# A change to a kernel

A Trainium2 kernel in raw Bass. Each change is traced through the code before it is run; then its result is given, and at the end why.

## The reference

~~~python
import math
import jax, jax.numpy as jnp
from jax import lax
import numpy as np
D_MODEL = 1024
BATCH = 1
SEQ = 1024
DEPTH = 2
N_MIXERS = 2
N_HEADS = 8
HEAD_DIM = 64
V_DIM = 2 * HEAD_DIM
Q_BLOCK = 128
ROPE_THETA = 10000.0
CONV_WIDTH = 3
D_FF = 2816
RMS_EPS = 1e-5
N_ATTN_LAYERS = (DEPTH + N_MIXERS - 1) // N_MIXERS
N_CONV_LAYERS = (DEPTH + N_MIXERS - 2) // N_MIXERS
kernel_name = 'hybrid_diffattn_shortconv_encoder'
def rms_norm(x, g):
    xf = x.astype(jnp.float32)
    y = xf * lax.rsqrt(jnp.mean(xf * xf, axis=-1, keepdims=True) + RMS_EPS)
    return (y * g.astype(jnp.float32)).astype(x.dtype)
def dwconv3(x, w):
    xp = jnp.pad(x, ((0, 0), (1, 1), (0, 0)))
    return xp[:, :-2] * w[0] + xp[:, 1:-1] * w[1] + xp[:, 2:] * w[2]
def rotary_cos_sin(positions, dim):
    inv_freq = ROPE_THETA ** (-jnp.arange(0, dim, 2, dtype=jnp.float32) / dim)
    ang = positions.astype(jnp.float32)[..., None] * inv_freq
    return jnp.cos(ang), jnp.sin(ang)
def apply_rotary(x, cos, sin):
    x1, x2 = jnp.split(x.astype(jnp.float32), 2, axis=-1)
    c = cos[:, :, None, :]
    s = sin[:, :, None, :]
    return jnp.concatenate([x1 * c - x2 * s, x2 * c + x1 * s], axis=-1).astype(x.dtype)
def diff_attention(h, positions, w_qkv, lq1, lk1, lq2, lk2, subln_g, w_o, lambda_init):
    B, S, _ = h.shape
    q, k, v = jnp.split(h @ w_qkv, 3, axis=-1)
    q = q.reshape(B, S, 2 * N_HEADS, HEAD_DIM)
    k = k.reshape(B, S, 2 * N_HEADS, HEAD_DIM)
    v = v.reshape(B, S, N_HEADS, V_DIM)
    cos, sin = rotary_cos_sin(positions, HEAD_DIM)
    q = apply_rotary(q, cos, sin) * (HEAD_DIM ** -0.5)
    k = apply_rotary(k, cos, sin)
    q = q.reshape(B, S, N_HEADS, 2, HEAD_DIM)
    k = k.reshape(B, S, N_HEADS, 2, HEAD_DIM)
    lq1f, lk1f = lq1.astype(jnp.float32), lk1.astype(jnp.float32)
    lq2f, lk2f = lq2.astype(jnp.float32), lk2.astype(jnp.float32)
    lam = jnp.exp(jnp.sum(lq1f * lk1f)) - jnp.exp(jnp.sum(lq2f * lk2f)) + lambda_init
    nb = S // Q_BLOCK
    qb = q.reshape(B, nb, Q_BLOCK, N_HEADS, 2, HEAD_DIM).transpose(1, 0, 2, 3, 4, 5)
    def attend(q_blk):
        s = jnp.einsum('bqhcd,bkhcd->bhcqk', q_blk, k, preferred_element_type=jnp.float32)
        p = jax.nn.softmax(s, axis=-1)
        a = p[:, :, 0] - lam * p[:, :, 1]
        return jnp.einsum('bhqk,bkhe->bqhe', a.astype(v.dtype), v)
    o = lax.map(attend, qb)
    o = o.transpose(1, 0, 2, 3, 4).reshape(B, S, N_HEADS, V_DIM)
    o = rms_norm(o, subln_g) * (1.0 - lambda_init)
    return o.reshape(B, S, N_HEADS * V_DIM) @ w_o
def short_conv_mixer(h, w_in, conv_w, w_out):
    b, c, u = jnp.split(h @ w_in, 3, axis=-1)
    return (b * dwconv3(c * u, conv_w)) @ w_out
def conv_ffn(h, w_up, conv_w, conv_b, w_down):
    u = dwconv3(h @ w_up, conv_w) + conv_b
    gate, val = jnp.split(u, 2, axis=-1)
    return (jax.nn.silu(gate) * val) @ w_down
def setup_inputs(seed: int = 0) -> dict:
    key = jax.random.key(seed)
    ks = jax.random.split(key, 24)
    def nrm(k, shape, scale):
        return jax.random.normal(k, shape, dtype=jnp.float32) * scale
    NA, NC, L = N_ATTN_LAYERS, N_CONV_LAYERS, DEPTH
    x = nrm(ks[0], (BATCH, SEQ, D_MODEL), 1.0)
    positions = jnp.broadcast_to(jnp.arange(SEQ, dtype=jnp.int32), (BATCH, SEQ))
    return {
        'x': x,
        'positions': positions,
        'attn_norm_g': 1.0 + nrm(ks[1], (NA, D_MODEL), 0.02),
        'attn_w_qkv': nrm(ks[2], (NA, D_MODEL, 3 * D_MODEL), D_MODEL ** -0.5),
        'attn_lambda_q1': nrm(ks[3], (NA, HEAD_DIM), 0.1),
        'attn_lambda_k1': nrm(ks[4], (NA, HEAD_DIM), 0.1),
        'attn_lambda_q2': nrm(ks[5], (NA, HEAD_DIM), 0.1),
        'attn_lambda_k2': nrm(ks[6], (NA, HEAD_DIM), 0.1),
        'attn_subln_g': 1.0 + nrm(ks[7], (NA, V_DIM), 0.02),
        'attn_w_o': nrm(ks[8], (NA, D_MODEL, D_MODEL), D_MODEL ** -0.5),
        'conv_norm_g': 1.0 + nrm(ks[9], (NC, D_MODEL), 0.02),
        'conv_w_in': nrm(ks[10], (NC, D_MODEL, 3 * D_MODEL), D_MODEL ** -0.5),
        'conv_w': nrm(ks[11], (NC, CONV_WIDTH, D_MODEL), CONV_WIDTH ** -0.5),
        'conv_w_out': nrm(ks[12], (NC, D_MODEL, D_MODEL), D_MODEL ** -0.5),
        'ffn_norm_g': 1.0 + nrm(ks[13], (L, D_MODEL), 0.02),
        'ffn_w_up': nrm(ks[14], (L, D_MODEL, 2 * D_FF), D_MODEL ** -0.5),
        'ffn_conv_w': nrm(ks[15], (L, CONV_WIDTH, 2 * D_FF), CONV_WIDTH ** -0.5),
        'ffn_conv_b': nrm(ks[16], (L, 2 * D_FF), 0.02),
        'ffn_w_down': nrm(ks[17], (L, D_FF, D_MODEL), D_FF ** -0.5),
        'final_norm_g': 1.0 + nrm(ks[18], (D_MODEL,), 0.02),
    }
def reference(x, positions, attn_norm_g, attn_w_qkv, attn_lambda_q1, attn_lambda_k1, attn_lambda_q2, attn_lambda_k2, attn_subln_g, attn_w_o, conv_norm_g, conv_w_in, conv_w, conv_w_out, ffn_norm_g, ffn_w_up, ffn_conv_w, ffn_conv_b, ffn_w_down, final_norm_g):
    for i in range(DEPTH):
        if i % N_MIXERS == 0:
            a = i // N_MIXERS
            lambda_init = 0.8 - 0.6 * math.exp(-0.3 * i)
            h = rms_norm(x, attn_norm_g[a])
            x = x + diff_attention(h, positions, attn_w_qkv[a], attn_lambda_q1[a], attn_lambda_k1[a],
                                   attn_lambda_q2[a], attn_lambda_k2[a], attn_subln_g[a], attn_w_o[a],
                                   lambda_init)
        else:
            c = i // N_MIXERS
            h = rms_norm(x, conv_norm_g[c])
            x = x + short_conv_mixer(h, conv_w_in[c], conv_w[c], conv_w_out[c])
        h = rms_norm(x, ffn_norm_g[i])
        x = x + conv_ffn(h, ffn_w_up[i], ffn_conv_w[i], ffn_conv_b[i], ffn_w_down[i])
    return rms_norm(x, final_norm_g)
_drawn_inputs = setup_inputs
def setup_inputs(seed=0):
    import zlib
    import numpy as np
    out = dict(_drawn_inputs(seed))
    spreads = {}
    factors = {'attn_lambda_q2': 35.789,
     'attn_subln_g': 2.86,
     'conv_norm_g': 2.721,
     'ffn_norm_g': 2.842,
     'ffn_conv_b': 2.929,
     'final_norm_g': 8.422}
    for name, (base, spread) in spreads.items():
        noise = np.random.default_rng([zlib.crc32(name.encode()), seed]).standard_normal(out[name].shape)
        drawn = base * np.exp(spread * noise) if base else spread * noise
        out[name] = __import__('jax').numpy.asarray(drawn.astype(out[name].dtype))
    for name, factor in factors.items():
        out[name] = (out[name] * factor).astype(out[name].dtype)
    return out
~~~

## The kernel

This version passes the check below. Parts that the changes do not touch are left out, as marked.

~~~python
from contextlib import ExitStack
import numpy as np
import concourse.bass as bass
from concourse import mybir
F32 = mybir.dt.float32
F32R = mybir.dt.float32r
I32 = mybir.dt.int32
ALU = mybir.AluOpType
ACT = mybir.ActivationFunctionType
AX_X = mybir.AxisListType.X
P = 128
D = 1024
S = 1024
KT = D // P
HALF = 512
# ... lines 16 to 18 left out
HEADS = 8
HD = 64
VD = 2 * HD
QT = S // P
EPS = 1e-5
# ... lines 24 to 36 left out
T_QKV = 0
T_WO = T_QKV + 3 * HEADS
# ... lines 39 to 43 left out
def wait(eng, sem, value):
    if isinstance(value, int) and value <= 0:
        return
    eng.wait_ge(sem, value)
def build(nc, x_in, positions, weights, params_in, consts_in, lams_in, out):
    ctx = ExitStack()
    with ctx:
        def sb(name, shape, dt=F32, stack=ctx):
            return stack.enter_context(nc.sbuf_tensor(name, shape, dt))
        def sem(name):
            return ctx.enter_context(nc.semaphore(name))
# ... lines 55 to 57 left out
        X = sb("X", [P, KT, S])
        XGh = sb("XGh", [P, KT, S], F32R)
        XGl = sb("XGl", [P, KT, S], F32R)
        Wraw = sb("Wraw", [P, 2, 1024])
        Wh = sb("Wh", [P, 2, 1024], F32R)
        Wl = sb("Wl", [P, 2, 1024], F32R)
        R = sb("R", [P, S])
        acc = sb("acc", [P, S])
        sq = sb("sq", [P, 2, S])
        cu = sb("cu", [P, S + 2])
        par = sb("par", [P, N_PARAM])
        con = sb("con", [P, N_CONST])
        ones = sb("ones", [P, P])
        lam = sb("lam", [P, 8])
        nb = sb("nb", [P, 4])
        rsum = sb("rsum", [P, 2, QT])
        coef = sb("coef", [P, 4])
        epsb = sb("epsb", [P, 1])
        with ExitStack() as one:
            Yh = sb("Yh", [P, KT, S], F32R, one)
            Yl = sb("Yl", [P, KT, S], F32R, one)
        with ExitStack() as two:
            Hh = sb("Hh", [P, 2, S], F32R, two)
            Hl = sb("Hl", [P, 2, S], F32R, two)
            rawg = sb("rawg", [P, S + 2], F32, two)
            rawv = sb("rawv", [P, S + 2], F32, two)
            Tg = sb("Tg", [P, S], F32, two)
            Tv = sb("Tv", [P, 2, S], F32, two)
# ... lines 86 to 95 left out
        V = [XGh[:, 6, :], XGh[:, 7, :]]
# ... lines 97 to 109 left out
        def slot(s):
            return PS[:, s * 1024:(s + 1) * 1024]
        def gcol(norm, kt):
            return par[:, C_NORM + norm * KT + kt:C_NORM + norm * KT + kt + 1]
        w_in = [sem("w_in0"), sem("w_in1")]
        w_hi, w_lo = sem("w_hi"), sem("w_lo")
        x_in_sem = [sem(f"x_in{k}") for k in range(KT)]
        x_again = [sem(f"x_again{k}") for k in range(2)]
        first_in = [sem("k_first"), sem("q_first"), sem("v_first")]
        small_in, ones_set, pos_in = sem("small_in"), sem("ones_set"), sem("pos_in")
# ... lines 120 to 126 stand in the diff
        vt_done, vt_out, q_out, k_out = sem("vt_done"), sem("vt_out"), sem("q_out"), sem("k_out")
        q_st, k_st, v_st = sem("q_stored"), sem("k_stored"), sem("v_stored")
        tab, sin_done = sem("rotary_tables"), sem("sin_done")
        lam_sum, lam_exp, lam_done = sem("lam_sum"), sem("lam_exp"), sem("lam_done")
        land_in = [sem(f"landed{r}") for r in range(5)]
        kh_made, kl_made, qh_made, ql_made = sem("kh_made"), sem("kl_made"), sem("qh_made"), sem("ql_made")
        vh_made, vl_made = sem("vh_made"), sem("vl_made")
        s_done, nb_done, e_done = sem("s_done"), sem("nb_done"), sem("e_done")
        inv_done, co_done, a_done, t_done = sem("inverse_done"), sem("coef_done"), sem("a_done"), sem("t_done")
        ah_made, al_made = sem("ah_made"), sem("al_made")
        s0sq_done, dg_done = sem("s0sq_done"), sem("dg_done")
        pv_half = sem("pv_half")
        pv_done, o_copied, o_sq, ss_done = sem("pv_done"), sem("o_copied"), sem("o_squared"), sem("ss_done")
        ln_done, z_done, o_scaled = sem("ln_done"), sem("z_done"), sem("o_scaled")
        yh_made, yl_made = sem("yh_made"), sem("yl_made")
        dense_done = [sem("dense0_done"), sem("dense1_done")]
        c_done, c_free, cu_made, ct_mid, ct_made = (sem("conv_mm_done"), sem("conv_mm_free"), sem("cu_made"),
                                                    sem("ct_mid"), sem("ct_made"))
        cy_made, cyh, cyl, c_pad = sem("cy_made"), sem("cyh_made"), sem("cyl_made"), sem("conv_pad")
        F = [{k: sem(f"f{l}_{k}") for k in ("done", "free", "mid", "tap", "conv", "silu", "h", "hh", "hl", "pad")}
             for l in range(2)]
        block = ctx.enter_context(nc.Block())
        def load_tile(eng, n, s):
            wait(eng, w_lo, n - 1)
            eng.dma_start(Wraw[:, s, :], weights[bass.ds(n, 1)].rearrange("a p n -> p (a n)")).then_inc(w_in[s], 16)
        def split_hi(act, n_half, s, done, jobs):
            wait(act, done, jobs)
            act.wait_ge(w_in[s], 16 * (n_half + 1))
            act.activation(Wh[:, s, :], Wraw[:, s, :], ACT.Copy).then_inc(w_hi, 1)
        def split_lo(pool, n, s):
            pool.wait_ge(w_hi, n + 1)
            pool.tensor_tensor(Wl[:, s, :], Wraw[:, s, :], Wh[:, s, :].bitcast(F32), ALU.subtract).then_inc(w_lo, 1)
        def products(pe, ps, wh, wl, mh, ml, first, last):
            for w, m, begin in ((wh, mh, first), (wh, ml, False), (wl, mh, False)):
                for h in range(2):
                    ins = pe.matmul(ps[:, h * HALF:(h + 1) * HALF], w, m[:, h * HALF:(h + 1) * HALF],
                                    start=begin, stop=last and w is wl)
            return ins
        def full_job(pe, n, s, ps_slot, mh, ml, done, ready=None):
            pe.wait_ge(w_lo, n + 1)
            for kt in range(KT):
                if ready is not None:
                    pe.wait_ge(ready[0], kt + 1)
                    pe.wait_ge(ready[1], kt + 1)
                c = slice(kt * P, (kt + 1) * P)
                ins = products(pe, slot(ps_slot), Wh[:, s, c], Wl[:, s, c], mh[:, kt, :], ml[:, kt, :],
# ... lines 173 to 179 stand in the diff
            ins.then_inc(N[n]["sum"], 1)
        def x_ready(eng, n, kt):
            if n == 0:
# ... lines 183 to 214 stand in the diff
        def conv_col(ft, c):
            return par[:, bass.ds(ft * 3 + (C_CONV + c), 1)]
        def lagged(q, first, tail):
            return (not first or q >= 0) and (not tail or q < QT)
        def on(q, first, tail):
            return q % 2 == 0 and lagged(q, first, tail)
        def run_steps(eng, step, last):
            for ii in range(QT):
                step(0, ii, first=True, parity=0)
            with eng.Fori(0, HEADS // 2 - 1) as pair:
# ... lines 225 to 241 left out
        def _(sp):
            sp.dma_start(X[:, 0, :], x_in[0]).then_inc(x_in_sem[0], 16)
            sp.dma_start(par[:, :], params_in).then_inc(small_in, 16)
            sp.dma_start(con[:, :], consts_in).then_inc(small_in, 16)
            load_tile(sp, 0, 0)
            sp.dma_start(lams, lams_in.partition_broadcast(P)).then_inc(small_in, 16)
            for kt in range(1, KT):
# ... lines 249 to 255 stand in the diff
            def load_part(dst, dram, h, c, landed):
                for half in range(2):
                    sp.dma_start(dst[half * HD:(half + 1) * HD, :],
                                 dram[bass.ds(h, 1), c * HD:(c + 1) * HD, :].rearrange("a p n -> p (a n)")
# ... lines 260 to 273 left out
            sp.wait_ge(N[0]["r"], 1)
# ... lines 275 to 309 left out
            sp.wait_ge(kl_made, 2 * HEADS)
            sp.wait_ge(ql_made, 4 * HEADS)
            sp.dma_start(X[:, 4:8, :], x_in[4:8].rearrange("k p n -> p k n")).then_inc(x_again[1], 16)
            sp.wait_ge(t_done, HEADS * QT)
            sp.dma_start(X[:, 0:4, :], x_in[0:4].rearrange("k p n -> p k n")).then_inc(x_again[0], 16)
# ... lines 315 to 317 left out
            for kt in range(KT):
                sp.wait_ge(final_out, kt + 1)
                sp.dma_start(out[kt], X[:, kt, :]).then_inc(stored, 16)
            sp.wait_ge(stored, 16 * KT)
        @block.tensor
        def _(pe):
            def v_transpose(h):
                pe.wait_ge(v_out, h + 1)
                wait(pe, vt_out, h)
                for t in range(KT):
                    ins = pe.transpose(slot(3)[:, t * P:(t + 1) * P], v_res[:, t * P:(t + 1) * P], ident)
                ins.then_inc(vt_done, 1)
            def qkv_pair(pair, first):
                for a in range(2):
                    h = pair * 2 + a
                    n = pair * 6 + a * 3
# ... lines 334 to 348 stand in the diff
            with pe.Fori(1, HEADS // 2) as pair:
                qkv_pair(pair, False)
            def scores(h, i, q, parity):
                for c in range(2):
# ... lines 353 to 356 left out
                    wait(pe, e_done, 2 * i + c - 1)
                    for half in range(2):
# ... lines 359 to 361 left out
                        ins = pe.matmul(slot(c)[:, cols], qs, Kl[parity][c][:, cols], start=False, stop=True)
                    ins.then_inc(s_done, 1)
            def transposes(i, q):
                pe.wait_ge(a_done, i + 1)
                wait(pe, al_made, i)
                for t in range(KT):
                    ins = pe.transpose(slot(2)[:, t * P:(t + 1) * P], P1[q % 4][:, t * P:(t + 1) * P], ident)
                ins.then_inc(t_done, 1)
            def values(h, u, quarter, part):
                b = quarter % 2
                if part == 0:
                    pe.wait_ge(al_made, 2 * u + 2)
                    wait(pe, o_sq, u)
                if quarter == 0:
                    pe.wait_ge(vl_made, 2 * h + part + 1)
                for t in range(4 * part, 4 * part + 4):
                    c = slice(t * P, (t + 1) * P)
                    for w, m in ((0, Ah[b]), (0, Al[b]), (1, Ah[b])):
                        first, last = t == 0 and w == 0 and m is Ah[b], t == KT - 1 and w == 1
                        ins = pe.matmul(slot(3)[:, 0:2 * P], V[w][:, c], m[:, t, :], start=first, stop=last)
                ins.then_inc((pv_half, pv_done)[part], 1)
            def subln_sum(u, quarter):
                pe.wait_ge(o_sq, u + 1)
                pe.wait_ge(dg_done, 2 * u + 2)
                wait(pe, ln_done, u)
                pe.matmul(slot(3)[:, HALF:HALF + 2 * P], ones[:, :], osq, start=True, stop=False)
                for t in range(2):
                    b = 2 * quarter + t
# ... lines 390 to 395 stand in the diff
                    scores(h, i, ii, parity)
                if lagged(ii - 2, first, tail):
                    transposes(i - 2, (ii - 2) % QT)
                if on(ii - 6, first, tail):
                    subln_sum(h * 4 + (ii - 6) // 2, (ii - 6) // 2 % 4)
                if on(ii - 4, first, tail):
# ... lines 402 to 407 stand in the diff
            run_steps(pe, step, 12)
            def dense(d, base):
                def pair_of(pair):
                    for a in range(2):
# ... lines 412 to 422 stand in the diff
                def up(g, j, first=False):
                    if not first:
                        pe.wait_ge(f["free"], up_job(g, j, first) - 3)
                    full_job(pe, up_tile(g, j, first) + base, j % 2, j, XGh, XGl, f["done"],
                             (N[norm]["hi"], N[norm]["lo"]) if first and j == 0 else None)
                def last_down_ahead():
                    pe.wait_ge(f["hh"], 2 * LAST + 1)
                    pe.wait_ge(f["hl"], 2 * LAST + 1)
                    pe.wait_ge(w_lo, base + down_tile(LAST, 0, True) + 1)
# ... lines 432 to 435 left out
                def down(g, final=False):
# ... lines 437 to 440 left out
                    for m in range(KT):
                        d, s = m // 4, (m // 4 + (0 if final else 1)) % 2
                        if m % 4 == 0:
                            pe.wait_ge(w_lo, base + down_tile(g, d, final) + 1)
                        ps = (m + (0 if final else 1)) % 4
                        if final and m >= 4:
                            pe.wait_ge(N[norm + 1]["x"], m - 3)
                        else:
                            pe.wait_ge(f["free"], down_job(g, m, final) - 3)
                        for k in ((1,) if final and m < 4 else (0, 1)):
                            c = slice((2 * (m % 4) + k) * P, (2 * (m % 4) + k + 1) * P)
                            ins = products(pe, slot(ps), Wh[:, s, c], Wl[:, s, c], Hh[:, k, :], Hl[:, k, :],
                                           k == 0, k == 1)
                        ins.then_inc(f["done"], 1)
                pe.wait_ge(N[norm]["x"], KT - 1)
                up(0, 0, True)
# ... lines 457 to 463 stand in the diff
                    down(g - 1)
                    for j in (1, 2, 3):
                        up(g, j)
                down(LAST, True)
            ffn(0, T_FFN0, 1)
            def conv_pair(pair, first):
                for a in range(2):
                    for j in range(3):
                        n = pair * 6 + a * 3 + j
                        wait(pe, c_free, n - 2)
# ... lines 474 to 477 left out
            pe.wait_ge(N[2]["x"], KT - 1)
# ... lines 479 to 485 left out
            square_sum(pe, 4)
        @block.scalar
        def _(act):
            def w_hi_static(n, done=None, jobs=0):
# ... lines 490 to 500 stand in the diff
                    for j in range(3):
# ... lines 502 to 514 stand in the diff
            for pair in range(HEADS // 2):
                qkv_pair(pair, pair == 0)
                if pair == 1:
                    for c in range(2):
                        act.wait_ge(first_in[0], 64)
                        act.activation(Kh[0][c], land_first[c], ACT.Copy).then_inc(kh_made, 1)
# ... lines 521 to 528 left out
            def k_hi(h, parity, c):
# ... lines 530 to 532 left out
                act.activation(Kh[parity][c], land[c], ACT.Copy).then_inc(kh_made, 1)
            def q_hi(h, c, part):
# ... lines 535 to 538 left out
                act.activation(Q_later[c][:, cols], land[2 + c][:, cols], ACT.Copy, scale=-SCALE).then_inc(qh_made, 1)
            def v_hi(h, part):
                cols = slice(part * HALF, (part + 1) * HALF)
                wait(act, (pv_half, pv_done)[part], 4 * h)
                act.wait_ge(*((first_in[2], 16) if is_first(h) else (land_in[4], 16 * h)))
                act.activation(V[0][:, cols], land[4][:, cols], ACT.Copy).then_inc(vh_made, 1)
            def step(h, ii, first=False, tail=False, parity=0):
# ... lines 546 to 553 left out
                if not tail:
                    act.wait_ge(nb_done, 2 * i + 1)
                    wait(act, a_done, i - 1)
                    act.activation(P0[ii % 2], slot(0), ACT.Exp, bias=nb[:, 2 * (ii % 2):2 * (ii % 2) + 1],
                                   scale=-1.0, accum_out=rsum[:, 0, ii:ii + 1]).then_inc(e_done, 1)
                    act.wait_ge(nb_done, 2 * i + 2)
                    wait(act, t_done, i - 3)
                    act.activation(P1[ii % 4], slot(1), ACT.Exp, bias=nb[:, 2 * (ii % 2) + 1:2 * (ii % 2) + 2],
                                   scale=-1.0, accum_out=rsum[:, 1, ii:ii + 1]).then_inc(e_done, 1)
# ... lines 563 to 568 left out
                if on(ii - 5, first, tail):
# ... lines 570 to 572 left out
                    act.activation(osb, slot(3)[:, 0:2 * P], ACT.Copy, scale=lam[:, 5:6]).then_inc(o_copied, 1)
                    wait(act, ss_done, u)
                    act.activation(osq, slot(3)[:, 0:2 * P], ACT.Square).then_inc(o_sq, 1)
                if on(ii - 8, first, tail):
                    u, uq = h * 4 + (ii - 8) // 2, (ii - 8) // 2
                    act.wait_ge(o_scaled, u + 1)
                    act.activation(Yh[:, bass.ds(h + uq // 4, 1), uq % 4 * 2 * P:(uq % 4 + 1) * 2 * P], ot3, ACT.Copy
                                   ).then_inc(yh_made, 1)
# ... lines 581 to 592 left out
            def dense(d, base, norm):
                for kt in range(KT):
                    w_hi_static(base + kt + 2, dense_done[d], kt + 1)
                    norm_act(act, norm, kt)
            dense(0, T_WO, 1)
            def ffn(l, base, norm):
                f = F[l]
                def split_next(t_half, s, jobs):
                    split_hi(act, base // 2 + t_half, s, f["done"], jobs)
                def up(g, j, first):
                    t_off = j if first else (0, 3, 4, 5)[j]
# ... lines 604 to 610 stand in the diff
                        wait(act, f["h"], 2 * g + ht)
                        dst = Tg[:, :]
                    else:
                        wait(act, f["hl"], 2 * g + ht - 1)
                        dst = Tv[:, ht, :]
                    act.activation(dst, raws[kind][:, 1:S + 1], ACT.Identity, bias=ffn_col(l, g, ht, kind, 3),
                                   scale=ffn_col(l, g, ht, kind, 1)).then_inc(f["mid"], 1)
# ... lines 618 to 620 left out
                    else:
                        act.wait_ge(f["h"], 2 * g + ht + 1)
                        act.activation(Hh[:, ht, :], Tv[:, ht, :], ACT.Copy).then_inc(f["hh"], 1)
# ... lines 624 to 631 left out
                for m in range(KT):
                    if m % 4 == 3 and norm < 3:
                        w_hi_static(base + down_tile(LAST, m // 4, True) + 2, f["done"], down_job(LAST, m, True) + 1)
                    norm_act(act, norm + 1, m)
            ffn(0, T_FFN0, 1)
            def conv_pair(pair, first):
                for a in range(2):
                    ft = pair * 2 + a
                    for j in range(3):
# ... lines 641 to 647 stand in the diff
                    act.wait_ge(cy_made, ft + 1)
                    act.activation(Yh[:, bass.ds(ft, 1), :], sq[:, 0:1, :], ACT.Copy).then_inc(cyh, 1)
            conv_pair(0, True)
            with act.Fori(1, KT // 2) as pair:
# ... lines 652 to 658 stand in the diff
            dve.memset(ones[:, :], 1.0).then_inc(ones_set, 1)
# ... lines 660 to 665 stand in the diff
            for c in range(2):
                pr = cu[:, 4 * HD + c * HD:4 * HD + (c + 1) * HD]
                dve.tensor_tensor(pr, lams[:, 2 * c * HD:(2 * c + 1) * HD], lams[:, (2 * c + 1) * HD:(2 * c + 2) * HD],
                                  ALU.mult).then_inc(lam_sum, 1)
                dve.wait_ge(lam_sum, 2 * c + 1)
                dve.reduce_sum(lam[:, c:c + 1], pr, axis=AX_X).then_inc(lam_sum, 1)
            dve.tensor_scalar(lam[:, 5:6], par[:, C_SUBG:C_SUBG + 1], 1.0 - LAMBDA_INIT, None, ALU.mult
                              ).then_inc(lam_done, 1)
            dve.wait_ge(pos_in, 16)
            ang, k_ = sin_r, cos_r
            tabled(1, dve.tensor_scalar(ang, rot_a.bitcast(I32), con[:, C_FREQ:C_FREQ + 1], None, ALU.mult))
            tabled(2, dve.tensor_scalar(k_, ang, 1.0 / (2.0 * np.pi), MAGIC, ALU.mult, ALU.add))
            tabled(3, dve.tensor_scalar(k_, k_, -MAGIC, None, ALU.add))
            for t in range(3):
                tabled(4 + t, dve.scalar_tensor_tensor(out=ang, in0=k_, scalar=-TWO_PI[t], in1=ang,
                                                       op0=ALU.mult, op1=ALU.add))
            tabled(7, dve.tensor_scalar(k_, ang, float(np.pi / 2), -2.0 * np.pi, ALU.is_gt, ALU.mult))
            tabled(8, dve.scalar_tensor_tensor(out=k_, in0=ang, scalar=float(np.pi / 2), in1=k_,
# ... lines 684 to 690 stand in the diff
                                     op0=ALU.add, op1=ALU.subtract).then_inc(lam_done, 1)
            tabled(11, dve.tensor_tensor(cos_r, cos_r, R[:, :], ALU.mult))
            tabled(12, dve.scalar_tensor_tensor(out=sin_r, in0=sin_r, scalar=con[:, C_SIGN:C_SIGN + 1], in1=R[:, :],
                                                op0=ALU.mult, op1=ALU.mult))
            def rotate(n_done, n_rot, ps_slot, res, out_sem, h, st_sem, before, count):
                dve.wait_ge(qkv_done, n_done)
                wait(dve, before, count)
                dve.tensor_tensor(rot_a, slot(ps_slot), cos_r, ALU.mult).then_inc(rot_sum, 1)
                for q in range(4):
                    o, i = slice(32 * q, 32 * q + 32), slice(32 * (q ^ 1), 32 * (q ^ 1) + 32)
                    ins = dve.tensor_tensor(rot_b[o], slot(ps_slot)[i], sin_r[o], ALU.mult)
                ins.then_inc(rot_read, 1)
                dve.wait_ge(rot_sum, n_rot)
                dve.wait_ge(rot_read, n_rot)
                wait(dve, st_sem, h * 16)
                dve.tensor_tensor(res, rot_a, rot_b, ALU.add).then_inc(out_sem, 1)
            def qkv_head(h):
                dve.wait_ge(qkv_done, 3 * h + 1)
                wait(dve, vt_done, h)
                dve.tensor_tensor(v_res, slot(0), R[:, :], ALU.mult).then_inc(v_out, 1)
                rotate(3 * h + 2, 2 * h + 1, 1, q_res, q_out, h, q_st, k_out, h)
                rotate(3 * h + 3, 2 * h + 2, 2, k_res, k_out, h, k_st, q_out, h + 1)
            def q_lo(h, c, part, src):
                up, cols = slice(HD, P), slice(part * HALF, (part + 1) * HALF)
                dve.wait_ge(qh_made, 4 * h + 2 * part + c + 1)
                dst = Q_of(h)[c][up, cols]
                dve.scalar_tensor_tensor(out=dst, in0=src[c][up, cols], scalar=-SCALE, in1=dst.bitcast(F32),
                                         op0=ALU.mult, op1=ALU.subtract).then_inc(ql_made, 1)
# ... lines 719 to 727 left out
            def minimum(i, ii, c):
                b = 2 * (ii % 2) + c
                dve.wait_ge(s_done, 2 * i + c + 1)
                dve.tensor_reduce(nb[:, b:b + 1], slot(c), axis=AX_X, op=ALU.min).then_inc(nb_done, 1)
            def step(h, ii, first=False, tail=False, parity=0):
# ... lines 733 to 735 left out
                if lagged(ii - 1, first, tail):
                    dve.wait_ge(e_done, 2 * i)
                    wait(dve, co_done, 2 * i - 2)
                    dve.reciprocal(coef[:, 0:1], rsum[:, 1, (ii - 1) % QT:(ii - 1) % QT + 1]).then_inc(inv_done, 1)
                if not tail:
                    minimum(i, ii, 1)
                if lagged(ii - 1, first, tail):
                    q = (ii - 1) % QT
                    dve.wait_ge(co_done, 2 * i)
                    dve.scalar_tensor_tensor(out=P1[q % 4], in0=P1[q % 4], scalar=coef[:, 3:4],
                                             in1=P0[q % 2], op0=ALU.mult, op1=ALU.add).then_inc(a_done, 1)
                if lagged(ii - 2, first, tail):
# ... lines 748 to 750 left out
                    dve.tensor_tensor(Al[q // 2 % 2][:, :, cols], slot(2).rearrange("p (t n) -> p t n", n=P),
# ... lines 752 to 755 left out
                    q_lo(h + 1, ii - 5, 0, land[2:4])
            run_steps(dve, step, 9)
            def add_and_norm(kt, ps_slot, done, jobs, norm):
                dve.wait_ge(done, jobs)
# ... lines 760 to 765 stand in the diff
                add_and_norm(kt, kt % 2, dense_done[0], kt + 1, 1)
            norm_lo(dve, 1, KT - 1)
            def ffn(l, norm):
                f = F[l]
                for t in (rawg, rawv):
                    dve.memset(t[:, 0:1], 0.0)
# ... lines 772 to 778 stand in the diff
                    raw = raws[kind]
                    dve.tensor_tensor(raw[:, 1:S + 1], slot(j), R[:, :], ALU.mult).then_inc(f["free"], 1)
                    T = Tg[:, :] if kind == 0 else Tv[:, ht, :]
                    dve.wait_ge(f["mid"], 4 * g + j + 1)
                    dve.scalar_tensor_tensor(out=T, in0=raw[:, 0:S], scalar=ffn_col(l, g, ht, kind, 0), in1=T,
                                             op0=ALU.mult, op1=ALU.add).then_inc(f["tap"], 1)
                    dve.wait_ge(f["tap"], 4 * g + j + 1)
                    dve.scalar_tensor_tensor(out=T, in0=raw[:, 2:S + 2], scalar=ffn_col(l, g, ht, kind, 2), in1=T,
                                             op0=ALU.mult, op1=ALU.add).then_inc(f["conv"], 1)
                    if kind == 1:
                        dve.wait_ge(f["conv"], 4 * g + j + 1)
                        dve.wait_ge(f["silu"], 2 * g + ht + 1)
                        dve.tensor_tensor(T, Tg[:, :], T, ALU.mult).then_inc(f["h"], 1)
# ... lines 792 to 796 left out
                with dve.Fori(1, GROUPS) as g:
                    up(g, 0, False)
                    for m in range(KT):
                        dve.wait_ge(f["done"], down_job(g - 1, m, False) + 1)
                        dve.tensor_tensor(X[:, m, :], slot((m + 1) % 4), X[:, m, :], ALU.add).then_inc(f["free"], 1)
                    for j in (1, 2, 3):
                        up(g, j, False)
                for m in range(KT):
                    add_and_norm(m, m % 4, f["done"], down_job(LAST, m, True) + 1, norm + 1)
                if norm < 3:
                    norm_lo(dve, norm + 1, KT - 1)
            ffn(0, 1)
# ... lines 809 to 815 stand in the diff
                dve.wait_ge(c_done, n + 1)
                dve.tensor_tensor(c_t, slot(0), R[:, :], ALU.mult).then_inc(c_free, 1)
                dve.wait_ge(c_done, n + 2)
                wait(dve, cyl, ft)
                dve.tensor_tensor(u_t, slot(1), R[:, :], ALU.mult).then_inc(c_free, 1)
                dve.wait_ge(c_free, n + 2)
                dve.tensor_tensor(cu[:, 1:S + 1], c_t, u_t, ALU.mult).then_inc(cu_made, 1)
                dve.wait_ge(ct_mid, ft + 1)
                for e, (off, tap) in enumerate(((0, 0), (2, 2))):
                    dve.scalar_tensor_tensor(out=T, in0=cu[:, off:off + S], scalar=conv_col(ft, tap), in1=T,
                                             op0=ALU.mult, op1=ALU.add).then_inc(ct_made, 1)
                    dve.wait_ge(ct_made, 2 * ft + e + 1)
                dve.wait_ge(c_done, n + 3)
                dve.tensor_tensor(c_t, slot(2), R[:, :], ALU.mult).then_inc(c_free, 1)
                dve.wait_ge(c_free, n + 3)
                dve.tensor_tensor(u_t, T, c_t, ALU.mult).then_inc(cy_made, 1)
                dve.wait_ge(cyh, ft + 1)
                dve.tensor_tensor(Yl[:, bass.ds(ft, 1), :], sq[:, 0:1, :], Yh[:, bass.ds(ft, 1), :].bitcast(F32),
                                  ALU.subtract).then_inc(cyl, 1)
            conv_tile(0)
            with dve.Fori(1, KT) as ft:
                conv_tile(ft)
            for kt in range(KT):
# ... lines 839 to 854 stand in the diff
                pool.tensor_tensor(Kl[parity][c], src[c], Kh[parity][c].bitcast(F32), ALU.subtract).then_inc(kl_made, 1)
            def v_lo(h, part):
                cols = slice(part * HALF, (part + 1) * HALF)
# ... lines 858 to 860 left out
            for begin, end in ((1, 7), (7, T_WO // 2 + 1)):
# ... lines 862 to 868 left out
            def step(h, ii, first=False, tail=False, parity=0):
                i = h * QT + ii
                if lagged(ii - 1, first, tail):
                    q = (ii - 1) % QT
                    pool.wait_ge(inv_done, i)
                    pool.tensor_tensor(coef[:, 1:2], coef[:, 0:1], lam[:, 4:5], ALU.mult).then_inc(co_done, 1)
                    pool.wait_ge(co_done, 2 * i - 1)
                    wait(pool, a_done, i - 1)
                    pool.tensor_tensor(coef[:, 3:4], coef[:, 1:2], rsum[:, 0, q:q + 1], ALU.mult).then_inc(co_done, 1)
                    wait(pool, dg_done, i - 1)
# ... lines 879 to 881 left out
                    wait(pool, ss_done, h * 4 + (ii - 9) // 2 + 2)
                    pool.tensor_tensor(dg[:, q * P:(q + 1) * P], con[:, C_EPSI:C_EPSI + P],
                                       coef[:, 2:3].to_broadcast([P, P]), ALU.mult).then_inc(dg_done, 1)
                if on(ii - 9, first, tail):
                    u, uq = h * 4 + (ii - 9) // 2, (ii - 9) // 2
                    dst = bass.ds(h + uq // 4, 1), slice(uq % 4 * 2 * P, (uq % 4 + 1) * 2 * P)
                    pool.wait_ge(yh_made, u + 1)
                    pool.tensor_tensor(Yl[:, dst[0], dst[1]], ot3, Yh[:, dst[0], dst[1]].bitcast(F32), ALU.subtract
                                       ).then_inc(yl_made, 1)
                if on(ii - 7, first, tail):
                    u = h * 4 + (ii - 7) // 2
                    pool.wait_ge(z_done, u + 1)
                    wait(pool, yl_made, u)
                    pool.tensor_tensor(ot, osb, z, ALU.mult).then_inc(o_scaled, 1)
                if tail:
# ... lines 897 to 899 left out
                if ii in (5, 6) and not is_last(h):
                    k_lo(h + 1, 1 - parity, ii - 5, land)
            run_steps(pool, step, 15)
# ... lines 903 to 909 stand in the diff
                        split_lo(pool, pair * 2 + a, a)
                for m in range(KT):
# ... lines 912 to 918 stand in the diff
                for a in range(2):
                    split_lo(pool, pair * 2 + a, a)
            dense(T_COUT, 3)
            ffn(T_FFN1, 3)
def _up_tiles(w):
    n = w.shape[1] // P
    return w.reshape(KT, P, n, P).transpose(2, 1, 0, 3).reshape(n, P, D)
def _down_tiles(w):
    return w.reshape(GROUPS, 2, P, 2, 4, P).transpose(0, 3, 2, 4, 1, 5).reshape(GROUPS, 2, P, D)
# ... lines 928 to 934 left out
def kernel(x, positions, attn_norm_g, attn_w_qkv, attn_lambda_q1, attn_lambda_k1, attn_lambda_q2, attn_lambda_k2,
# ... lines 936 to 959 left out
    ins = {
# ... lines 961 to 972 left out
~~~

## The check

Each version is built for the chip and then run in the instruction-level simulator with its race detector on. The run must end, and the outputs must be finite and agree with the reference within bounds. A version can fail by a data race, a semaphore race, a deadlock, NaN or inf, wrong values, a read of memory that it has not written, or a refusal by the build. The simulator fills memory that was never written with NaN and refuses most reads of bytes that still belong to an earlier tile. The race detector takes semaphore waits and drains, with what follows from them, as order. Queue order serves between TensorE's matmuls and transposes, except in the row-tile case below; on another engine it does not order a compute instruction's write after an earlier compute instruction's read, whatever the distance. It also counts as data races, when nothing orders them, two engines on one PSUM bank and 32-partition quadrant, reads included; two matmuls from different row tiles of one tiling mode into one bank and quadrant; and two Pool instructions in which different Q7 cores both read or both write the same 16 partitions, the cores being counted from each operand's start partition. A wait on an engine's compute instruction covers its earlier compute instructions. Most reads of SBUF or PSUM bytes last written under another tensor's name are refused, padding included.

## Change 1, to the kernel above

~~~diff
--- before.py
+++ after.py
@@ -120,7 +120,7 @@
         lam_ch = sem("lam_ch")
         stored = sem("stored")
         N = [dict(x=sem(f"n{n}_x_final"), hi=sem(f"n{n}_hi"), lo=sem(f"n{n}_lo"), sq=sem(f"n{n}_sq"),
-                  used=sem(f"n{n}_sq_used"), sum=sem(f"n{n}_sum"), root=sem(f"n{n}_root"), r=sem(f"n{n}_r"))
+                  used=sem(f"n{n}_sq_used"), sum=sem(f"n{n}_sum"), read=sem(f"n{n}_sum_read"), r=sem(f"n{n}_r"))
              for n in range(5)]
         final_out = sem("final_out")
         qkv_done, v_out, rot_read, rot_sum = sem("qkv_done"), sem("v_out"), sem("rot_read"), sem("rot_sum")
@@ -173,7 +173,7 @@
                                kt == 0, kt == KT - 1)
             ins.then_inc(done, 1)
         def square_sum(pe, n):
-            pe.wait_ge(N[n]["used"], KT)
+            pe.wait_ge(N[n]["used"], KT - 1)
             for h in range(2):
                 ins = pe.matmul(slot(3)[:, h * HALF:(h + 1) * HALF], ones[:, :], acc[:, h * HALF:(h + 1) * HALF],
                                 start=True, stop=True)
@@ -183,32 +183,33 @@
                 eng.wait_ge(x_in_sem[kt], 16)
             else:
                 eng.wait_ge(N[n]["x"], kt + 1)
+        def norm_hi(act, n, kt):
+            x_ready(act, n, kt)
+            act.activation(XGh[:, kt, :], X[:, kt, :], ACT.Copy, scale=gcol(n, kt)).then_inc(N[n]["hi"], 1)
+        def norm_square(act, n, kt):
+            x_ready(act, n, kt)
+            wait(act, N[n]["used"], kt - 2)
+            dst = acc[:, :] if kt == 0 else sq[:, kt % 2, :]
+            act.activation(dst, X[:, kt, :], ACT.Square).then_inc(N[n]["sq"], 1)
         def norm_act(act, n, kt):
-            x_ready(act, n, kt)
             if n < 4:
-                act.activation(XGh[:, kt, :], X[:, kt, :], ACT.Copy, scale=gcol(n, kt)).then_inc(N[n]["hi"], 1)
-            wait(act, N[n]["used"], kt - 1)
-            act.activation(sq[:, kt % 2, :], X[:, kt, :], ACT.Square).then_inc(N[n]["sq"], 1)
+                norm_hi(act, n, kt)
+            norm_square(act, n, kt)
         def norm_lo(dve, n, kt):
             dve.wait_ge(N[n]["hi"], kt + 1)
             dve.scalar_tensor_tensor(out=XGl[:, kt, :], in0=X[:, kt, :], scalar=gcol(n, kt),
                                      in1=XGh[:, kt, :].bitcast(F32), op0=ALU.mult, op1=ALU.subtract
                                      ).then_inc(N[n]["lo"], 1)
-        def norm_sum(pool, n, kt):
-            pool.wait_ge(N[n]["sq"], kt + 1)
-            if kt == 0:
-                ins = pool.tensor_copy(acc[:, :], sq[:, 0, :])
-            else:
-                pool.wait_ge(N[n]["used"], kt)
-                ins = pool.tensor_tensor(acc[:, :], acc[:, :], sq[:, kt % 2, :], ALU.add)
-            ins.then_inc(N[n]["used"], 1)
-        def norm_root(act, n):
+        def norm_sum(eng, n, kt):
+            eng.wait_ge(N[n]["sq"], kt + 1)
+            wait(eng, N[n]["used"], kt - 1)
+            eng.tensor_tensor(acc[:, :], acc[:, :], sq[:, kt % 2, :], ALU.add).then_inc(N[n]["used"], 1)
+        def norm_factor(act, n):
+            act.preload_act_table_set("natural_log_exp_and_others")
             act.wait_ge(N[n]["sum"], 1)
-            act.activation(sq[:, 0, :], slot(3), ACT.Sqrt, bias=epsb[:, 0:1], scale=1.0 / D).then_inc(N[n]["root"], 1)
-        def norm_r(dve, n):
-            dve.wait_ge(N[n]["root"], 1)
-            dve.reciprocal(R[:, :], sq[:, 0, :]).then_inc(N[n]["r"], 1)
-            dve.wait_ge(N[n]["r"], 1)
+            act.activation(R[:, :], slot(3), ACT.Ln, bias=epsb[:, 0:1], scale=1.0 / D).then_inc(N[n]["read"], 1)
+            act.wait_ge(N[n]["read"], 1)
+            act.activation(R[:, :], R[:, :], ACT.Exp, scale=-0.5).then_inc(N[n]["r"], 1)
         def ffn_col(l, g, ht, kind, c):
             k = C_FFN + ((l * FT + ht) * 2 + kind) * 4 + c
             return par[:, k:k + 1] if is_first(g) else par[:, bass.ds(g * 16 + k, 1)]
@@ -249,7 +250,7 @@
                 sp.dma_start(X[:, kt, :], x_in[kt]).then_inc(x_in_sem[kt], 16)
             load_tile(sp, 1, 1)
             sp.wait_ge(N[0]["lo"], KT)
-            sp.wait_ge(N[0]["used"], KT)
+            sp.wait_ge(N[0]["sq"], KT)
             sp.dma_start(rot_a.bitcast(I32), positions.partition_broadcast(P)).then_inc(pos_in, 16)
             def whole(dram, h):
                 return dram[bass.ds(h, 1)].rearrange("a p n -> p (a n)")
@@ -334,15 +335,15 @@
                     wait(pe, v_out, h)
                     full_job(pe, n, a, 0, XGh, XGl, qkv_done,
                              (N[0]["hi"], N[0]["lo"]) if first and a == 0 else None)
-                    if first and a == 0:
-                        square_sum(pe, 0)
                     wait(pe, rot_read, 2 * h - 1)
                     full_job(pe, n + 1, (a + 1) % 2, 1, XGh, XGl, qkv_done)
                     if first and a == 0:
-                        pe.wait_ge(N[0]["root"], 1)
-                    v_transpose(h)
+                        square_sum(pe, 0)
                     wait(pe, rot_read, 2 * h)
                     full_job(pe, n + 2, a, 2, XGh, XGl, qkv_done)
+                    if first and a == 0:
+                        pe.wait_ge(N[0]["read"], 1)
+                    v_transpose(h)
             pe.wait_ge(ones_set, 1)
             pe.wait_ge(small_in, 48)
             qkv_pair(0, True)
@@ -390,6 +391,17 @@
                     ins = pe.matmul(slot(3)[:, HALF + t * P:HALF + (t + 1) * P], ones[:, :],
                                     dg[:, b * P:(b + 1) * P], start=False, stop=t == 1)
                 ins.then_inc(ss_done, 1)
+            def dense_ahead(a, kts):
+                pe.wait_ge(w_lo, T_WO + a + 1)
+                pe.wait_ge(e_done, 2 * HEADS * QT)
+                for kt in kts:
+                    pe.wait_ge(yh_made, 4 * kt + 4)
+                    pe.wait_ge(yl_made, 4 * kt + 4)
+                    c = slice(kt * P, (kt + 1) * P)
+                    ins = products(pe, slot(a), Wh[:, a, c], Wl[:, a, c], Yh[:, kt, :], Yl[:, kt, :],
+                                   kt == 0, kt == KT - 1)
+                if kt == KT - 1:
+                    ins.then_inc(dense_done[0], 1)
             def step(h, ii, first=False, tail=False, parity=0):
                 i = h * QT + ii
                 if not tail:
@@ -402,6 +414,8 @@
                     values(h, h * 4 + (ii - 4) // 2, (ii - 4) // 2 % 4, 0)
                 if on(ii - 5, first, tail):
                     values(h, h * 4 + (ii - 5) // 2, (ii - 5) // 2 % 4, 1)
+                if tail:
+                    dense_ahead(*((0, (0, 1)), (0, (2, 3)), (0, (4, 5, 6)), (1, (0, 1, 2)), (1, (3, 4, 5, 6)))[ii - QT])
             pe.wait_ge(v_out, HEADS)
             pe.wait_ge(rot_read, 2 * HEADS)
             pe.wait_ge(vt_out, HEADS)
@@ -412,11 +426,13 @@
                         n = pair * 2 + a
                         wait(pe, N[1 + 2 * d]["x"], n - 1)
                         full_job(pe, n + base, a, a, Yh, Yl, dense_done[d])
-                pair_of(0)
+                if d == 0:
+                    for a in range(2):
+                        dense_ahead(a, (KT - 1,))
+                else:
+                    pair_of(0)
                 with pe.Fori(1, KT // 2) as pair:
                     pair_of(pair)
-            pe.wait_ge(yh_made, 4 * HEADS)
-            pe.wait_ge(yl_made, 4 * HEADS)
             dense(0, T_WO)
             def ffn(l, base, norm):
                 f = F[l]
@@ -457,7 +473,7 @@
                 square_sum(pe, norm)
                 for j in (1, 2):
                     up(0, j, True)
-                pe.wait_ge(N[norm]["root"], 1)
+                pe.wait_ge(N[norm]["read"], 1)
                 up(0, 3, True)
                 with pe.Fori(1, GROUPS) as g:
                     up(g, 0)
@@ -490,11 +506,13 @@
                 split_hi(act, n // 2, n % 2, done, jobs)
             act.wait_ge(small_in, 48)
             act.wait_ge(ones_set, 1)
-            norm_act(act, 0, 0)
+            norm_hi(act, 0, 0)
             w_hi_static(0)
             for kt in range(1, KT):
-                norm_act(act, 0, kt)
+                norm_hi(act, 0, kt)
             w_hi_static(1)
+            for kt in range(KT):
+                norm_square(act, 0, kt)
             def qkv_pair(pair, first):
                 for a in range(2):
                     h = pair * 2 + a
@@ -502,13 +520,13 @@
                         c = 3 * a + j
                         split_hi(act, pair * 3 + (c + 2) // 2, c % 2, qkv_done, pair * 6 + c + 1)
                         if first and c == 0:
-                            norm_root(act, 0)
+                            norm_factor(act, 0)
                             act.wait_ge(tab, 10)
                             act.activation(sin_r, sin_r, ACT.Sin).then_inc(sin_done, 1)
                             act.activation(cos_r, cos_r, ACT.Sin).then_inc(sin_done, 1)
                             act.wait_ge(lam_sum, 4)
                             act.activation(lam[:, 2:4], lam[:, 0:2], ACT.Exp).then_inc(lam_exp, 1)
-                        if j == 1:
+                        if j == 2:
                             act.wait_ge(vt_done, h + 1)
                             wait(act, v_st, h * 16)
                             act.activation(vt_res, slot(3), ACT.Copy).then_inc(vt_out, 1)
@@ -604,7 +622,7 @@
                     t_half = (t_off + 2) // 2 if first else 2 + (g - 1) * 3 + (t_off + 2) // 2
                     split_next(t_half, t_off % 2, up_job(g, j, first) + 1)
                     if first and j == 0:
-                        norm_root(act, norm)
+                        norm_factor(act, norm)
                     kind, ht = j % 2, j // 2
                     act.wait_ge(f["free"], up_job(g, j, first) + 1)
                     if kind == 0:
@@ -641,7 +659,7 @@
                         c = 3 * a + j
                         split_hi(act, T_CIN // 2 + pair * 3 + (c + 2) // 2, c % 2, c_done, pair * 6 + c + 1)
                         if first and c == 0:
-                            norm_root(act, 2)
+                            norm_factor(act, 2)
                         if j == 1:
                             act.wait_ge(cu_made, ft + 1)
                             act.activation(sq[:, 1, :], cu[:, 1:S + 1], ACT.Copy, scale=conv_col(ft, 1)).then_inc(ct_mid, 1)
@@ -652,7 +670,7 @@
                 conv_pair(pair, False)
             dense(1, T_COUT, 3)
             ffn(1, T_FFN1, 3)
-            norm_root(act, 4)
+            norm_factor(act, 4)
         @block.vector
         def _(dve):
             dve.memset(epsb[:, :], EPS)
@@ -660,6 +678,8 @@
             dve.wait_ge(small_in, 48)
             for kt in range(KT):
                 norm_lo(dve, 0, kt)
+            for kt in range(1, KT):
+                norm_sum(dve, 0, kt)
             def tabled(count, ins):
                 ins.then_inc(tab, 1)
                 dve.wait_ge(tab, count)
@@ -684,7 +704,7 @@
                                                op0=ALU.add, op1=ALU.add))
             tabled(9, dve.tensor_scalar(k_, k_, PI_IN, -PI_IN, ALU.min, ALU.max))
             tabled(10, dve.tensor_scalar(ang, ang, PI_IN, -PI_IN, ALU.min, ALU.max))
-            norm_r(dve, 0)
+            dve.wait_ge(N[0]["r"], 1)
             dve.wait_ge(sin_done, 2)
             dve.wait_ge(lam_exp, 1)
             dve.scalar_tensor_tensor(out=lam[:, 4:5], in0=lam[:, 3:4], scalar=-LAMBDA_INIT, in1=lam[:, 2:3],
@@ -760,6 +780,8 @@
                 dve.tensor_tensor(X[:, kt, :], slot(ps_slot), X[:, kt, :], ALU.add).then_inc(N[norm]["x"], 1)
                 if norm < 4 and kt:
                     norm_lo(dve, norm, kt - 1)
+                elif norm == 4 and kt > 1:
+                    norm_sum(dve, norm, kt - 1)
             dve.wait_ge(x_again[0], 16)
             dve.wait_ge(x_again[1], 16)
             for kt in range(KT):
@@ -772,7 +794,7 @@
                     ins = dve.memset(t[:, S + 1:S + 2], 0.0)
                 ins.then_inc(f["pad"], 1)
                 dve.wait_ge(f["pad"], 1)
-                norm_r(dve, norm)
+                dve.wait_ge(N[norm]["r"], 1)
                 def up(g, j, first):
                     kind, ht = j % 2, j // 2
                     dve.wait_ge(f["done"], up_job(g, j, first) + 1)
@@ -809,7 +831,7 @@
             dve.memset(cu[:, 0:1], 0.0)
             dve.memset(cu[:, S + 1:S + 2], 0.0).then_inc(c_pad, 1)
             dve.wait_ge(c_pad, 1)
-            norm_r(dve, 2)
+            dve.wait_ge(N[2]["r"], 1)
             def conv_tile(ft):
                 n = ft * 3
                 c_t, u_t, T = acc[:, :], sq[:, 0, :], sq[:, 1, :]
@@ -839,16 +861,14 @@
                 add_and_norm(kt, kt % 2, dense_done[1], kt + 1, 3)
             norm_lo(dve, 3, KT - 1)
             ffn(1, 3)
-            norm_r(dve, 4)
+            norm_sum(dve, 4, KT - 1)
+            dve.wait_ge(N[4]["r"], 1)
             for kt in range(KT):
                 dve.scalar_tensor_tensor(out=X[:, kt, :], in0=X[:, kt, :], scalar=gcol(4, kt), in1=R[:, :],
                                          op0=ALU.mult, op1=ALU.mult).then_inc(final_out, 1)
         @block.gpsimd
         def _(pool):
-            norm_sum(pool, 0, 0)
             split_lo(pool, 0, 0)
-            for kt in range(1, KT):
-                norm_sum(pool, 0, kt)
             split_lo(pool, 1, 1)
             def k_lo(h, parity, c, src):
                 pool.wait_ge(kh_made, 2 * h + c + 1)
@@ -903,7 +923,8 @@
             def dense(base, norm):
                 for kt in range(KT):
                     split_lo(pool, base + kt + 2, kt % 2)
-                    norm_sum(pool, norm, kt)
+                    if kt:
+                        norm_sum(pool, norm, kt)
             def ffn(base, norm):
                 with pool.Fori((base + 2) // 2, (base + 2 * FT + 2 * GROUPS) // 2) as pair:
                     for a in range(2):
@@ -912,7 +933,8 @@
                     if m % 4 == 3 and norm < 3:
                         n = base + down_tile(LAST, m // 4, True) + 2
                         split_lo(pool, n, n % 2)
-                    norm_sum(pool, norm + 1, m)
+                    if m and norm < 3:
+                        norm_sum(pool, norm + 1, m)
             dense(T_WO, 1)
             ffn(T_FFN0, 1)
             with pool.Fori((T_CIN + 2) // 2, (T_COUT + 2) // 2) as pair:
~~~

### Trace

1. Hunks in order.
   - Semaphore `root` becomes `read` ("sum_read").
   - `square_sum` waits `used` at 7 instead of 8.
   - `norm_act` splits into `norm_hi` and `norm_square`. Square 0 goes to `acc`, the others to `sq[:, kt % 2]`.
   - `norm_sum` runs on either engine. `norm_factor` writes `R` on ACT by Ln, then Exp. `norm_r` is gone.
   - SP waits `sq` 8 before the positions DMA.
   - PE QKV order: the square sum moves after job 1, and `v_transpose` after job 2.
   - `dense_ahead` fills slots 0 and 1 in the attention tail, and `dense(0)` finishes them.
   - ACT sends `vt_res` at j == 2. DVE takes the sums of norms 0 and 4. Pool loses them.

2. Square buffers. `wait(act, N[n]["used"], kt - 2)` gives no wait for kt 0, 1, 2. These write `acc`, `sq[1]` and `sq[0]`, each for the first time in the norm. Square 3 rewrites `sq[1]` and waits `used` 1, which is sum 1, its reader. Square 4 waits 2, and square 7 waits 5, the reader of `sq[1]` from square 5. No overlap remains.

3. Sums. Sum 1 waits `sq` 2, so both `acc` and `sq[1]` are written. Sum 2 waits `sq` 3 and `used` 1, and sum 7 waits 8 and 6. That makes seven increments, and `square_sum` waits `KT - 1` = 7. The counts agree. The last sum comes after square 7, so all of `acc` is final.

4. Does ACT's write of `acc` in a later norm hit an older reader? The write follows `x_ready`, N[n]["x"] >= 1 from DVE. For norm 2 the PE read of norm 1 lies behind sum, `R` and then DVE. For norm 3 the conv users of `acc` and `sq` are DVE and ACT. ACT waits on a later DVE add, and a wait covers earlier instructions. For norm 1, tile 0's `dense_done` follows the PE wait for `yl_made` 32, so the Pool and ACT output work is done. The hazard is closed in each case.

5. `R`. Ln writes it and increments `read`, `act.wait_ge(N[n]["read"], 1)` stands before Exp, and Exp increments `r`. All DVE users wait `r` 1: norm 0 before `tabled(11, ...)`, the ffns, conv and the final loop. Old readers of `R`: Ln waits `sum`, which follows `used`, `sq` and the new `x` values, which DVE raised after its last `R` read. Value: exp(-0.5 ln(mean + eps)) is the reciprocal root. `epsb` was set before `ones_set`, which ACT waits for. The Trainium skill's ScalarE page on activation LUTs names `natural_log_exp_and_others` as holding both Ln and Exp. It does not say how the builder spells the preload.

6. Slot 3 after a sum. In the ffn, `up(0, 3, True)` waits `read` 1. In QKV, `v_transpose(0)` waits `read` and then `v_out` 1. For norm 4, slot 3 was read by DVE at m = 7, and sum 7 follows square 7, which follows x 8. Ordered.

7. SP's positions DMA into `rot_a`. The old wait was `used` 8; the new one is `sq` 8 with `lo` 8. If `rot_a` lies in `X`, its readers are `norm_hi`, `norm_square` and `norm_lo`, all covered. If it lay in `sq`, the DVE sums would be uncovered. The line placing `rot_a` is left out. The later reload of `X` fits the first placement, and no printed line shows the second.

8. First QKV head. ACT runs eight his, tiles 0 and 1, then eight squares. Squares 3 and up need DVE sums, and DVE reaches them after eight `norm_lo`, which need only his. PE job 0 needs his, los and tile 0. Job 1 needs tile 1, and then `used` 7. ACT splits tile 2 after `qkv_done` 1, then waits `sum`, which PE gives after job 1. DVE builds tables up to 10 without `R`; positions come from SP after `sq` 8. Then `r`, Sin, `v_out`. PE job 2 needs `w_lo` 3, already available. No cycle.

9. Moved `v_transpose`. Head h: ACT at j == 2 has split tile 3h + 4, which needs `qkv_done` 3h + 3, given before the transpose. DVE's `v_out` h + 1 needs `qkv_done` 3h + 1 and `vt_done` h, with no later transpose. PE job 3h + 3 into slot 0 waits `v_out` h + 1, and the next transpose waits `vt_out` h + 1. Head 0, a middle head 3 and head 7 follow the same chain. One place stays open: would SP hold tile 3h + 4 behind the `vt_out` store? SP's loop for that is left out, so nothing is claimed from it.

10. `dense_ahead`. The last transfers on PE are at ii 12 (`on(ii - 6)` with q = 6), so the tail is 8..12 and the tuple has five entries. Slot 0 gets kt 0,1 / 2,3 / 4,5,6; slot 1 gets 0,1,2 / 3..6; `dense(0)` adds kt 7 for each. `start` is true only at kt 0, `stop` only at 7, and `dense_done[0]` rises once per tile. No other tail matmul touches slots 0 and 1; transposes use slot 2, values and sub-norm sums slot 3. The accumulation bits of those banks stay intact.

11. Are slots 0 and 1 free? `e_done` 128 means both exps of i = 63 ended. They follow `nb_done` 127 and 128, so the DVE minima are also finished. Deadlock? Exp 63 needs `t_done` 60 and `a_done` 62, from work at or before step 7. The wait stands at the end of step 8, after the transposes of 62. Met.

12. Y rows. kt 6 waits `yh_made` 28 and `yl_made` 28. Quarter 27's sub-norm sum was issued by PE at head 7, ii 4, and Pool's low part comes at ii 7. Available before ii 10 without later PE work. kt 7 waits 32, after all PE steps. Later writes go to other rows.

13. Weights: `w_lo` 25 and 26 are tiles 24 and 25 in slots 0 and 1, split in QKV (Pool's pairs run to 12). Tile 26's high split waits `dense_done[0]` 1, after the last read of tile 24. In the loop, tile 2 waits `x` 1, the DVE read of slot 0. Closed.

14. Norm 4 on DVE: sums 1..6 inside adds 2..7 and sum 7 afterwards, which is seven. Pool skips them by `norm < 3`. At add 2, sum 1 needs square 1, which needs x 2, already given. The final in-place write to `X` follows `r`, hence all squares. Pool instructions lose only sums; `split_lo` keeps its own waits.

15. No fault found in the printed lines. The riskiest new access is the PE write into slots 0 and 1 during the tail, closed by `pe.wait_ge(e_done, 2 * HEADS * QT)`. The unprinted SP order and buffer placement leave some doubt. The forecast is a pass.

Verdict before the run: it passes the check (chance of passing: 80 in 100).

### Result

The version passed the check.

## Why change 1 passed

A near version produced NaN or inf:

~~~text
NonfiniteError: dt.float32@X_set:[[8192, 128], [1, 1024]]_acted has 129738 nonfinite elements, 98.98223876953125%
~~~

From that version to this one (the hunks that bear on the fault; 6 others are left out):

~~~diff
--- before.py
+++ after.py
@@ -204,10 +205,10 @@
             wait(eng, N[n]["used"], kt - 1)
             eng.tensor_tensor(acc[:, :], acc[:, :], sq[:, kt % 2, :], ALU.add).then_inc(N[n]["used"], 1)
-        def norm_r(dve, n):
-            dve.wait_ge(N[n]["sum"], 1)
-            dve.tensor_scalar(R[:, :], slot(3), 1.0 / D, None, ALU.mult).then_inc(N[n]["read"], 1)
-            dve.wait_ge(N[n]["read"], 1)
-            dve.tensor_scalar(R[:, :], R[:, :], EPS, -0.5, ALU.add, ALU.mult).then_inc(N[n]["r"], 1)
-            dve.wait_ge(N[n]["r"], 1)
+        def norm_factor(act, n):
+            act.preload_act_table_set("natural_log_exp_and_others")
+            act.wait_ge(N[n]["sum"], 1)
+            act.activation(R[:, :], slot(3), ACT.Ln, bias=epsb[:, 0:1], scale=1.0 / D).then_inc(N[n]["read"], 1)
+            act.wait_ge(N[n]["read"], 1)
+            act.activation(R[:, :], R[:, :], ACT.Exp, scale=-0.5).then_inc(N[n]["r"], 1)
         def ffn_col(l, g, ht, kind, c):
             k = C_FFN + ((l * FT + ht) * 2 + kind) * 4 + c
@@ -520,4 +521,5 @@
                         split_hi(act, pair * 3 + (c + 2) // 2, c % 2, qkv_done, pair * 6 + c + 1)
                         if first and c == 0:
+                            norm_factor(act, 0)
                             act.wait_ge(tab, 10)
                             act.activation(sin_r, sin_r, ACT.Sin).then_inc(sin_done, 1)
@@ -620,4 +622,6 @@
                     t_half = (t_off + 2) // 2 if first else 2 + (g - 1) * 3 + (t_off + 2) // 2
                     split_next(t_half, t_off % 2, up_job(g, j, first) + 1)
+                    if first and j == 0:
+                        norm_factor(act, norm)
                     kind, ht = j % 2, j // 2
                     act.wait_ge(f["free"], up_job(g, j, first) + 1)
@@ -655,4 +659,6 @@
                         c = 3 * a + j
                         split_hi(act, T_CIN // 2 + pair * 3 + (c + 2) // 2, c % 2, c_done, pair * 6 + c + 1)
+                        if first and c == 0:
+                            norm_factor(act, 2)
                         if j == 1:
                             act.wait_ge(cu_made, ft + 1)
@@ -665,6 +671,8 @@
             dense(1, T_COUT, 3)
             ffn(1, T_FFN1, 3)
+            norm_factor(act, 4)
         @block.vector
         def _(dve):
+            dve.memset(epsb[:, :], EPS)
             dve.memset(ones[:, :], 1.0).then_inc(ones_set, 1)
             dve.wait_ge(small_in, 48)
~~~

The delicate place is the row factor: `R` must be 1/sqrt(mean + EPS). In the passing version `norm_factor` computes Ln(slot(3)/D + EPS) into `R`, waits `N[n]["read"]`, then applies `ACT.Exp, scale=-0.5`, giving exp(-0.5 ln(mean + EPS)), the inverse root. `epsb` is set before `ones_set`, which ACT waits for.

The near version stopped short of that. Its `norm_r` wrote the sums scaled by 1/D, which is the mean, and then applied `EPS, -0.5, ALU.add, ALU.mult`, so `R` held -0.5·(mean + EPS): negative, and growing with the square of the residual instead of shrinking. Its buffers and ordering are not what the message complains of.

A norm then returns values cubic in x, and the FFN and conv mixer multiply such values together. Each layer therefore raises the magnitude steeply, likely until fp32 overflows. The message fits: an `_acted` operand of `X_set` shaped 128 by 1024 has 129738 of 131072 elements nonfinite, 98.98%. That is probably from a Square on one `X` tile; the message does not name the instruction, the norm or the first overflowing operation. The deciding rule is arithmetic, from the code and the reference's `rsqrt`. The Trainium skill's page on activation LUTs supports Ln and Exp sharing one set.

On a chip. No chip run of this version is shown, and a pass in the simulator leaves that open.

The trace in hindsight. The forecast was right. Step 5 decided it: it checked that Ln then Exp with scale -0.5 yields the inverse root, that the `read` wait separates them, and that `epsb` is ready. The inverse root is what the near version lacked; its two in-place steps were already separated by a `read` wait. The counts hold: seven `used` increments, `e_done` 128, `yh_made` 28 for kt 6, and five tail entries. Step 7 rested on the left-out placement of `rot_a`, and step 9 left SP's loop open; the pass shows neither fails in the simulator. Step 15 named the tail writes as riskiest, where the near failure lay in `R`.

To carry over. When a change rewrites a normalisation factor as several instructions, evaluate the chain symbolically against the reference's formula, including the final exponent and sign, and check the wait between the in-place steps.
